# A change to a kernel

A Trainium2 kernel in raw Bass. Each change is traced through the code before it is run; then its result is given, and at the end why.

## The inputs

From the reference program:

~~~python
D_MODEL = 1024
BATCH = 1
SEQ = 512
DEPTH = 2
A_HEAD_DIM = 64
A_Q_HEADS = 8
A_KV_HEADS = 2
WINDOW = 128
ROPE_THETA = 10000.0
B_HEADS = 4
B_HEAD_DIM = 128
B_CONV = 4
B_CHUNK = 64
LRU_WIDTH = D_MODEL
LRU_BLOCKS = 4
LRU_CONV = 4
LRU_C = 8.0
D_FF = 4 * D_MODEL
A_Q_W = A_Q_HEADS * A_HEAD_DIM
A_KV_W = A_KV_HEADS * A_HEAD_DIM
B_W = B_HEADS * B_HEAD_DIM
HYB_SPLITS = (A_Q_W, A_KV_W, A_KV_W, 3 * B_W, B_W, B_HEADS, B_HEADS)
HYB_PROJ = A_Q_W + 2 * A_KV_W + 4 * B_W + 2 * B_HEADS
MIX_W = A_Q_W + B_W
N_HYB = (DEPTH + 1) // 2
N_REC = DEPTH // 2
DN_ALPHA = (2 * DEPTH) ** 0.25
DN_BETA = (8 * DEPTH) ** -0.25
LN_EPS = 1e-5
NORM_EPS = 1e-6
HEAD_DIM = 64
A_GROUPS = ((128, 1), (512, 4), (2048, 16))
A_HEADS_PER_GROUP = 4
A_HEADS = A_HEADS_PER_GROUP * len(A_GROUPS)
A_WIDTH = A_HEADS * HEAD_DIM
B_HEADS_2 = D_MODEL // HEAD_DIM
B_WIDTH = B_HEADS_2 * HEAD_DIM
N_A = DEPTH // 2
N_B = DEPTH - N_A
D_FF_2 = 2816
CONV_W = 3
ROPE_DIM = HEAD_DIM // 4
BLK = 128
def setup_inputs(seed=0):
    out = dict(first_inputs(seed))
    for name, value in second_inputs(seed + 1).items():
        if name != "x":
            out[name + "_2"] = value
    return out
def setup_inputs(seed=0):
    import zlib
    import numpy as np
    out = dict(_drawn_inputs(seed))
    spreads = {}
    factors = {'hyb_sinks': 26.336,
     'hyb_a_log': 3.104,
     'hyb_norm_w': 23.337,
     'rec_b_a': 51.386,
     'rec_b_x': 8.0,
     'conv_b_2': 4.932}
    for name, (base, spread) in spreads.items():
        noise = np.random.default_rng([zlib.crc32(name.encode()), seed]).standard_normal(out[name].shape)
        drawn = base * np.exp(spread * noise) if base else spread * noise
        out[name] = __import__('jax').numpy.asarray(drawn.astype(out[name].dtype))
    for name, factor in factors.items():
        out[name] = (out[name] * factor).astype(out[name].dtype)
    return out
~~~

## The kernel

This version passes the check below. Parts that the changes do not touch are left out, as marked.

~~~python
import numpy as np
# ... lines 2 to 7 stand in the diff
ACT = mybir.ActivationFunctionType
ALU = mybir.AluOpType
AXX = mybir.AxisListType.X
T = 512
ALPHA = 4 ** 0.25
# ... lines 13 to 25 left out
SMALL = ["ident", "onesd", "ones", "rot1", "rot2", "causal"]
# ... lines 27 to 29 left out
    at, out = 0, {}
# ... lines 31 to 66 left out
class Signal:
    def __init__(self, sem):
        self.sem, self.n, self.value = sem, 0, {}
    def at(self, key, by=1):
        self.n += by
        self.value[key] = self.n
        return self.sem, by
    def at_all(self, keys):
        self.n += len(keys)
        for key in keys:
            self.value[key] = self.n
        return self.sem, len(keys)
class Lane:
    def __init__(self, e):
        self.e, self.met = e, {}
    def wait_ge(self, signal, key):
        if self.e is COUNT:
            return
        value = signal.value[key]
        if self.met.get(signal, 0) < value:
            self.met[signal] = value
            self.e.wait_ge(signal.sem, value)
class Count:
    def then_inc(self, sem, by):
        return self
# ... lines 92 to 97 left out
def build_program(nc, D):
    with ExitStack() as ctx:
# ... lines 100 to 102 left out
        def signal(name):
            signals.append(Signal(ctx.enter_context(nc.semaphore("s_" + name))))
            return signals[-1]
        WH = sb("WH", [128, NW, 1024], R)
        with nc.sbuf_tensor("WL", [128, NW, 1024], R) as WL:
# ... lines 108 to 110 left out
        with nc.sbuf_tensor("XH", [128, 8, T], R) as XH, nc.sbuf_tensor("XL", [128, 8, T], R) as XL:
            pass
        XF = sb("XF", [128, 16, T])
        Y = sb("Y", [128, 8, T])
        TM = sb("TM", [128, 8, T])
        with nc.sbuf_tensor("H", [128, 32, T], R) as H:
            pass
        AR = sb("AR", [128, 32, T])
        CST = sb("CST", [128, len(SMALL) * 128])
        COL = sb("COL", [128, 256])
# ... lines 121 to 123 left out
        PS = [ctx.enter_context(nc.psum_tensor(f"ps{i}", [128, T], F)) for i in range(8)]
        cst = {n: CST[:, 128 * i:128 * i + 128] for i, n in enumerate(SMALL)}
        ident, ones, onesd = cst["ident"], cst["ones"], cst["onesd"]
        EPS5, EPS6 = COL[:, 254:255], COL[:, 255:256]
        S1, S2, RS = TM[:, 0, :], TM[:, 1, :], TM[:, 2, :]
        XHS, XLS = [XH[:, k, :] for k in range(8)], [XL[:, k, :] for k in range(8)]
        Yf = Y[:, :, :].rearrange("p a b -> p (a b)")
# ... lines 131 to 136 left out
        def c_of(base, at, name, lo=0, hi=128):
            a, k = at[name]
            return base[lo:hi, a:a + k]
        def c0(name, lo=0, hi=128):
            return c_of(Yf, at0, name, lo, hi)
        def c2(name, lo=0, hi=128):
            return c_of(ARf[:, 18 * T:], at2, name, lo, hi)
        def f32(ap):
            return ap.bitcast(F)
        def sl(i):
            return AR[:, i, :]
        def run(steps, n=None):
            while n is None or n > 0:
                if next(steps, "end") == "end":
                    break
                n = None if n is None else n - 1
        PLAN = plan_units()
        UNIT = {}
        for u, (name, at, kb) in enumerate(PLAN):
# ... lines 156 to 163 left out
        def split_hi(act, upto):
            for u in range(act.units, min(upto, len(PLAN))):
                n, s = PLAN[u][2] * 128, u % NW
                act.wait_ge(raw[s], u)
                act.e.activation(WH[:, s, 0:n], RAW[:, s, 0:n], ACT.Copy).then_inc(*w_hi.at(u))
            act.units = max(act.units, min(upto, len(PLAN)))
        def split_lo(dve, upto):
            for u in range(dve.units, min(upto, len(PLAN))):
                n, s = PLAN[u][2] * 128, u % NW
                dve.wait_ge(w_hi, u)
                dve.e.tensor_tensor(WL[:, s, 0:n], RAW[:, s, 0:n], f32(WH[:, s, 0:n]), ALU.subtract).then_inc(*w_lo.at(u))
            dve.units = max(dve.units, min(upto, len(PLAN)))
        def split_for(split, lane, us, i, beside=0):
# ... lines 177 to 179 left out
        def split_last(split, lane, us, m, beside, last=True):
# ... lines 181 to 184 left out
        def claim(pe, b):
            for taken, key in pe.until.pop(b, []):
                pe.wait_ge(taken, key)
# ... lines 188 to 193 left out
        def unit(pe, u, b, xh, xl, ready, fill=None):
            kb = PLAN[u][2]
            claim(pe, b)
            pe.wait_ge(w_lo, u)
            for k in range(kb):
                pe.wait_ge(*ready[k])
                mm = three(pe, PS[b][:, :], u, k, xh[k], xl[k], k == 0, k == kb - 1)
                if k == kb - 1:
                    mm.then_inc(*unit_done.at(u))
                if fill:
                    fill(k)
# ... lines 205 to 217 left out
        def unit_tok(pe, us, banks, ready, strided, fill=None):
            n = len(us)
            slots, w = sorted(u % NW for u in us), 128 * n
            slots = slice(slots[0], slots[-1] + 1, max(slots[-1] - slots[0], 1))
            for b in banks:
                claim(pe, b)
            for u in us:
                pe.wait_ge(w_lo, u)
            for t in range(4):
                c = w * (t % (4 // n))
                out = PS[banks[t * n // 4]][:, c:c + w]
                for k in range(8):
                    tk = slice(t, T, 4) if strided else slice(128 * t, 128 * t + 128)
                    wh = WH[:, slots, 128 * k:128 * k + 128]
                    wl = WL[:, slots, 128 * k:128 * k + 128]
                    pe.wait_ge(*ready[k])
                    pe.e.matmul(out, XH[:, k, tk], wh, start=k == 0, stop=False)
                    pe.e.matmul(out, XL[:, k, tk], wh, start=False, stop=False)
                    mm = pe.e.matmul(out, XH[:, k, tk], wl, start=False, stop=k == 7)
                    if t == 3 and k == 7:
                        mm.then_inc(*unit_done.at_all(us))
                    if fill and k % 2:
                        fill(4 * t + k // 2)
# ... lines 241 to 243 left out
        c_vec, c_cst, c_c0, c_c2 = signal("c_vec"), signal("c_cst"), signal("c_c0"), signal("c_c2")
        eps_set, const_b = signal("eps"), signal("const_b")
        x_hi, x_lo, x_mix, x_norm = signal("x_hi"), signal("x_lo"), signal("x_mix"), signal("x_norm")
        ev_act, ev_dve, act_own, dve_own = signal("ev_act"), signal("ev_dve"), signal("act_own"), signal("dve_own")
# ... lines 248 to 250 left out
        gate_act, gate_dve, gate_pool = signal("gate_act"), signal("gate_dve"), signal("gate_pool")
        cv_act, cv_dve = signal("cv_act"), signal("cv_dve")
        rp_in, rp_rot, rp_sin, rp_cos, rp_out = [signal("rp_" + n) for n in ("in", "rot", "sin", "cos", "out")]
        nm_sq, nm_sum, nm_ln, nm_rs, nm_out = [signal("nm_" + n) for n in ("sq", "sum", "ln", "rs", "out")]
        at_s, at_mx, at_m, at_x, at_r, at_n = [signal("at_" + n) for n in ("s", "mx", "m", "x", "r", "n")]
        at_t, at_e, at_o, at_out = [signal("at_" + n) for n in ("t", "e", "o", "out")]
        d_pe, d_act = [signal(f"d_pe{h}") for h in range(4)], [signal(f"d_act{h}") for h in range(4)]
        d_dve, d_pool = [signal(f"d_dve{h}") for h in range(4)], [signal(f"d_pool{h}") for h in range(4)]
        pe_own, pool_own = signal("pe_own"), signal("pool_own")
# ... lines 260 to 541 left out
        def norm_behind(pe, n):
            def behind(v, k):
                if (v, k) == (0, 1):
                    stats_pe(pe, n, 1, n < 4)
            return behind
        def squares_behind(pe, key):
            def behind(k):
                if k == 7:
                    squares_pe(pe, key)
# ... lines 551 to 579 left out
                dve.e.tensor_tensor(XL[:, m, :], X[:, m, :], f32(XH[:, m, :]), ALU.subtract).then_inc(*x_lo.at(("hyb", m)))
# ... lines 581 to 635 left out
        def rope_pe(pe, key, u, b, dst, rot):
            pe.until[b] = [(rp_in, key)]
            rope_rot_pe(pe, key, dst, rot)
        def rope_rot_pe(pe, key, dst, rot, b=6):
            claim(pe, b)
            pe.wait_ge(rp_in, key)
            pe.e.matmul(PS[b][:, :], rot, dst, start=True, stop=True).then_inc(*rp_rot.at(key))
            pe.until[b] = [(rp_sin, key)]
        def rope_act(act, key, u, b, dst, scale, view=lambda bank: bank):
# ... lines 645 to 649 left out
        def rope_dve(dve, key, dst, sin, tmp):
            dve.wait_ge(rp_rot, key)
            dve.e.tensor_tensor(tmp, PS[6][:, :], sin, ALU.mult).then_inc(*rp_sin.at(key))
            dve.wait_ge(rp_sin, key)
            dve.wait_ge(rp_cos, key)
            dve.e.tensor_tensor(dst, dst, tmp, ALU.add).then_inc(*rp_out.at(key))
# ... lines 656 to 708 left out
        def mlp_act(act, l):
            w1, w2 = UNIT[f"w1_{l}"], UNIT[f"w2_{l}"]
            for what, q in MLP_PARTS:
                o = 16 * (q % 2)
                for m in range(8):
                    if what == "up":
# ... lines 715 to 724 left out
                        act.e.activation(H[:, o + m, :], h, ACT.Copy).then_inc(*h_hi.at((l, q, m)))
# ... lines 726 to 730 left out
        def mlp_dve(dve, l, take):
            w1, w2 = UNIT[f"w1_{l}"], UNIT[f"w2_{l}"]
            for what, q in MLP_PARTS:
                o = 16 * (q % 2)
                for m in range(8):
                    if what == "up":
# ... lines 737 to 741 left out
                        dve.e.tensor_tensor(H[:, o + 8 + m, :], h, f32(H[:, o + m, :]), ALU.subtract).then_inc(*h_lo.at((l, q, m)))
# ... lines 743 to 800 left out
        def ffn_act(act, l, n):
            up = UNIT[f"up_{l}"]
            def finish(q, m):
# ... lines 804 to 810 left out
                act.e.activation(H[:, o + m, :], g, ACT.Copy).then_inc(*h_hi.at((l, "f", q, m)))
            for what, q in FFN_PARTS:
# ... lines 813 to 831 left out
                for m in range(8):
                    split_last(split_hi, act, dn, m, 0, q == 2)
                    if q == 0:
                        act.wait_ge(unit_done, dn[m])
                        act.e.activation(Y[:, m, :], PS[m % 4][:, :], ACT.Copy).then_inc(*ev_act.at(dn[m]))
# ... lines 837 to 839 left out
        def ffn_dve(dve, l, n, take):
# ... lines 841 to 850 left out
            def finish(q, m):
# ... lines 852 to 858 left out
                dve.e.tensor_tensor(H[:, o + 8 + m, :], g, f32(H[:, o + m, :]), ALU.subtract).then_inc(*h_lo.at((l, "f", q, m)))
            for what, q in FFN_PARTS:
                if what == "up":
                    for m in range(PARTS[q]):
                        for s in range(2):
# ... lines 864 to 870 left out
                            dve.e.tensor_tensor(TM[:, 6 + s, :], PS[b][:, :], RS, ALU.mult).then_inc(*f_u.at((l, q, m, s)))
# ... lines 872 to 921 left out
        def mix_y_take_act(act, name):
            us, banks = UNIT[name], OUT_BANKS[name]
            def take(m, v):
                c, b = cols(v), m - 4 if m > 3 else banks[m]
                act.wait_ge(*done_of(us[m], v))
                act.e.activation(Y[:, m, c], PS[b][:, c], ACT.Copy).then_inc(*ev_act.at(y_there(name)(m, v)[1]))
# ... lines 928 to 973 left out
            squares_end_act(act, n)
        QKV, Z, QA = [sl(i) for i in range(12)], [sl(12 + i) for i in range(4)], [sl(16 + i) for i in range(4)]
        KA, VA, GR, BR = sl(20), sl(21), sl(22), sl(23)
        GROW = [sl(24 + i)[32:36, :] for i in range(5)]
# ... lines 978 to 983 stand in the diff
            us, ready = UNIT["hyb"], ready_of("hyb")
            run(beside(pe, us[:2], (0, 1), XHS, XLS, ready))
            pe.until[0] = [(ev_act, us[0])]
            pe.until[1] = [(cv_dve, (("hyb", 0), 0))]
            for i in range(1, 12):
                b = (i + 1) % 4
                unit_or_done(pe, us[i + 1], b, i + 1 < 2, ready)
                pe.until[b] = [(cv_dve, (("hyb", i), 0))]
            pe.wait_ge(c_cst, 0)
            def norm(m):
                b = 4 + m % 2
                claim(pe, b)
                pe.wait_ge(nm_sq, m)
                pe.e.matmul(PS[b][:, :], ones, TM[:, 2 + m % 2, :], start=True, stop=True).then_inc(*nm_sum.at(m))
                pe.until[b] = [(nm_ln, m)]
            for i in range(4):
                b = (13 + i) % 4
                unit(pe, us[13 + i], b, XHS, XLS, ready)
# ... lines 1002 to 1025 stand in the diff
        def hybrid_in_act(act):
            us = UNIT["hyb"]
            act.wait_ge(c_vec, 0)
            act.wait_ge(eps_set, 0)
            split_for(split_hi, act, us, 0, 2)
            act.wait_ge(unit_done, us[0])
            act.e.activation(BR[0:4, :], PS[0][0:4, :], ACT.Sigmoid).then_inc(*gate_act.at("beta"))
            act.e.activation(GROW[0], PS[0][32:36, :], ACT.Identity, bias=vec("dtb", 0, 1, 32, 36)).then_inc(*ev_act.at(us[0]))
            def decay():
                tables(act)
                act.e.activation(COL[32:36, 200:201], vec("alog", 0, 1, 32, 36), ACT.Exp).then_inc(*gate_act.at("exp(a)"))
                yield from softplus_act(act, "g", GROW[0], GROW[0], GROW[1:5], (ev_act, us[0]))
                for _ in range(5):
                    yield
            rows = decay()
            for i in range(12):
                split_for(split_hi, act, us, i + 1, 2)
                w = lambda j, i=i: vec("hcw", 4 * i + j)
                conv_act(act, ("hyb", i), QKV[i], PS[(i + 1) % 4][:, :], w, 4, 0.0, us[i + 1])
                if i < 3:
                    act.wait_ge(cv_dve, (("hyb", i), 0))
                    act.e.activation(QKV[i], QKV[i], ACT.Silu).then_inc(*act_own.at(("silu", i)))
                else:
                    run(rows, 2)
            run(rows)
            for i in range(3, 12):
# ... lines 1052 to 1057 stand in the diff
                if m > 1:
                    act.wait_ge(nm_out, m - 2)
                act.e.activation(rs, PS[4 + m % 2][:, :], ACT.Ln, bias=EPS6).then_inc(*nm_ln.at(m))
                act.wait_ge(nm_ln, m)
                act.e.activation(rs, rs, ACT.Exp, scale=-0.5).then_inc(*nm_rs.at(m))
            def begin(m):
                act.wait_ge(act_own, ("silu", m))
                if m > 1:
                    act.wait_ge(nm_sum, m - 2)
                act.e.activation(TM[:, 2 + m % 2, :], QKV[m], ACT.Square).then_inc(*nm_sq.at(m))
            for i in range(4):
# ... lines 1069 to 1071 left out
                act.e.activation(Z[i], PS[b][:, :], ACT.Copy).then_inc(*ev_act.at(u))
                for m in norms_beside(i)[0]:
                    finish(m)
                for m in norms_beside(i)[1]:
                    begin(m)
            for i in range(5):
                split_for(split_hi, act, us, 17 + i)
                rope_act(act, ("hyb", i), us[17 + i], (17 + i) % 4, QKA[i], 0.125 if i < 4 else 1.0)
# ... lines 1080 to 1085 stand in the diff
            split_for(split_hi, act, us, 22)
            act.wait_ge(unit_done, us[22])
            act.e.activation(VA, PS[2][:, :], ACT.Copy).then_inc(*ev_act.at(us[22]))
            tables(act)
# ... lines 1090 to 1097 stand in the diff
            dve.wait_ge(c_cst, 0)
            split_for(split_lo, dve, us, 0, 2)
            def decay():
                yield from softplus_dve(dve, "g", GROW[0], GROW[0], GROW[1:5])
                dve.wait_ge(gate_act, "exp(a)")
                dve.wait_ge(gate_dve, ("g", "out"))
                dve.e.tensor_scalar(GROW[0], GROW[0], COL[32:36, 200:201], -1.0, ALU.mult, ALU.mult).then_inc(*gate_dve.at("log decay"))
                yield
                dve.wait_ge(gate_dve, "log decay")
                for c, gs in enumerate(CH):
                    dve.e.tensor_tensor_scan(GR[32:36, gs], ones[32:36, :], GROW[0][:, gs], 0.0, ALU.mult, ALU.add).then_inc(*gate_dve.at(("decay", c)))
                    yield
            rows = decay()
            for i in range(12):
                split_for(split_lo, dve, us, i + 1, 2)
                w = lambda j, i=i: vec("hcw", 4 * i + j)
                conv_dve(dve, ("hyb", i), QKV[i], PS[(i + 1) % 4][:, :], w, 4)
                if i >= 3:
# ... lines 1116 to 1121 stand in the diff
                    dve.e.scalar_tensor_tensor(QKV[m], QKV[m], 128 ** -0.5, TM[:, 4 + m % 2, :], ALU.mult, ALU.mult).then_inc(*nm_out.at(m))
                else:
                    dve.e.tensor_tensor(QKV[m], QKV[m], TM[:, 4 + m % 2, :], ALU.mult).then_inc(*nm_out.at(m))
            for i in range(4):
# ... lines 1126 to 1145 stand in the diff
        WIN = [(j, n) for j in range(4) for n in range(4)]
        def win_keys(s):
            _, n = WIN[s]
            return max(n - 1, 0), 128 * (n + 1 - max(n - 1, 0))
        def win_p(s, hp):
            return TM[:, s % 3, 256 * hp:256 * hp + win_keys(s)[1]]
        def win_pt(s, hp, x):
            return TM[:, 3 + s % 2, 256 * hp + 128 * x:256 * hp + 128 * x + 128]
        def win_cols(s, k):
            at = 10 * (s % 3) + 2 * k
            return COL[:, at:at + 2]
        def window_pe(pe):
# ... lines 1158 to 1170 left out
            def turn(s):
                if s:
                    pe.wait_ge(at_e, s - 1)
                else:
                    claim(pe, 6)
                for hp in range(2):
                    pe.wait_ge(at_n, (s, hp))
                    for x in range(win_keys(s)[1] // 128):
                        at = 256 * hp + 128 * x
                        mm = pe.e.transpose(PS[6][:, at:at + 128], win_p(s, hp)[:, 128 * x:128 * x + 128], ident)
                mm.then_inc(*at_t.at(s))
            def out(s):
                j, n = WIN[s]
# ... lines 1184 to 1190 stand in the diff
                for x in range(nk // 128):
                    for hp in range(2):
                        lo = 64 * hp
                        mm = pe.e.matmul(PS[7][lo:lo + 64, 128 * n:128 * n + 128], VA[:, 128 * (k0 + x) + lo:128 * (k0 + x) + lo + 64],
# ... lines 1195 to 1204 left out
        def window_dve(dve):
            for i in range(len(WIN) + 3):
# ... lines 1207 to 1220 left out
                    dve.wait_ge(at_mx, i)
                    dve.e.scalar_tensor_tensor(win_cols(i, 1), sinks, -1.0, win_cols(i, 0), ALU.mult, ALU.min).then_inc(*at_m.at(i))
                    dve.wait_ge(at_m, i)
                    dve.e.tensor_tensor(win_cols(i, 3), sinks, win_cols(i, 1), ALU.add).then_inc(*at_m.at((i, "sinks")))
# ... lines 1225 to 1231 stand in the diff
                if 0 <= i - 1 < len(WIN):
                    s = i - 1
                    act.wait_ge(at_r, (s, "1/l"))
                    for hp in range(2):
                        act.e.activation(win_p(s, hp), win_p(s, hp), ACT.Copy, scale=win_cols(s, 4)[:, hp:hp + 1]).then_inc(*at_n.at((s, hp)))
                if 0 <= i - 2 < len(WIN):
# ... lines 1238 to 1242 left out
                    act.e.activation(TM[:, 3 + s % 2, :].rearrange("p (a b) -> p a b", a=2)[:, :, 0:nk],
                                     PS[6][:, :].rearrange("p (a b) -> p a b", a=2)[:, :, 0:nk], ACT.Copy).then_inc(*at_e.at(s))
                if i < len(WIN):
# ... lines 1246 to 1248 left out
                    act.e.activation(win_cols(i, 3), win_cols(i, 3), ACT.Exp)
                    for hp in range(2):
                        act.e.activation(win_p(i, hp), PS[4 + hp][:, 0:win_keys(i)[1]], ACT.Exp, bias=win_cols(i, 1)[:, hp:hp + 1],
                                         accum_out=win_cols(i, 2)[:, hp:hp + 1]).then_inc(*at_x.at((i, hp)))
# ... lines 1253 to 1259 stand in the diff
        bgcol = COL[:, 64:80].rearrange("p (c h) -> p c h", c=4)
        spare = [sl(24 + i) for i in range(8)] + [TM[:, 5, :], TM[:, 6, :], TM[:, 7, :], Y[:, 7, :]]
        def by4(t):
            return t.rearrange("p (c i) -> p c i", c=4)
# ... lines 1264 to 1279 left out
        def delta_pe(pe, h):
            P, Q, K, V, a_, c_, d_, e_, f_ = delta_tiles(h)
            did, dve, act, pool = d_pe[h], d_dve[h], d_act[h], d_pool[h]
            def four(key, a, b):
                for gs in CH:
                    mm = pe.e.matmul(P[:, gs], a[:, gs], b[:, gs], start=True, stop=True)
                mm.then_inc(*did.at(key))
            def turn(key, a):
                for gs in CH:
                    mm = pe.e.transpose(P[:, gs], a[:, gs], ident)
                mm.then_inc(*did.at(key))
            def halves(key, a, b):
                for c in range(4):
                    for lo in (0, 64):
                        mm = pe.e.matmul(P[lo:lo + 64, 64 * c:64 * c + 64], a(c, lo), b(c, lo), start=True, stop=True)
                mm.then_inc(*did.at(key))
            def block(t, half=0):
                return lambda c, lo: t[lo:lo + 64, 256 * half + 64 * c:256 * half + 64 * c + 64]
# ... lines 1298 to 1308 stand in the diff
            yield
            pe.wait_ge(dve, "qk")
            four("kk", K, a_)
            yield
            pe.wait_ge(dve, "at")
# ... lines 1314 to 1319 left out
            halves("tf", block(e_, 1), lambda c, lo: ident[lo:lo + 64, lo:lo + 64])
# ... lines 1321 to 1369 left out
            pe.e.matmul(P, ones, a_, start=True, stop=True).then_inc(*did.at("n"))
            pe.until[h] = [(act, "ln")]
            yield
        def delta_act(act, h):
            P, Q, K, V, a_, c_, d_, e_, f_ = delta_tiles(h)
# ... lines 1375 to 1377 left out
            act.e.activation(c_, P, ACT.Exp).then_inc(*did.at("eg"))
            act.e.activation(gl, P[:, 127:T:128], ACT.Exp).then_inc(*did.at("gl"))
            act.e.activation(kt, kt, ACT.Exp).then_inc(*did.at("kt"))
            act.wait_ge(dve, "dm")
            act.e.activation(d_, d_, ACT.Exp).then_inc(*did.at("dc"))
# ... lines 1383 to 1387 left out
            act.e.activation(K, P, ACT.Copy).then_inc(*did.at("kc"))
# ... lines 1389 to 1391 left out
            act.e.activation(blocks(e_), P[:, 0:256], ACT.Copy).then_inc(*did.at("Tt0"))
# ... lines 1393 to 1406 left out
            act.e.activation(c_, P, ACT.Ln, bias=EPS6, scale=1.0 / 128).then_inc(*did.at("ln"))
            act.wait_ge(did, "ln")
            act.e.activation(c_, c_, ACT.Exp, scale=-0.5).then_inc(*did.at("rs"))
            yield
            act.wait_ge(pool, "y")
            act.e.activation(XH[:, 4 + h, :], e_, ACT.Copy).then_inc(*x_hi.at(("hwo", 4 + h)))
        def delta_dve(dve, h):
            P, Q, K, V, a_, c_, d_, e_, f_ = delta_tiles(h)
# ... lines 1415 to 1418 left out
            dve.e.tensor_tensor(by4(d_), by4(P), along(gcol, h), ALU.subtract).then_inc(*did.at("d0"))
# ... lines 1420 to 1423 left out
            dve.e.tensor_tensor(a_, K, P, ALU.mult).then_inc(*did.at("kb"))
# ... lines 1425 to 1427 left out
            dve.e.tensor_tensor(d_, P, d_, ALU.mult).then_inc(*did.at("qk"))
# ... lines 1429 to 1431 left out
            dve.e.tensor_tensor(c_, P, e_, ALU.mult).then_inc(*did.at("at"))
# ... lines 1433 to 1435 left out
            dve.e.tensor_tensor(by4(V), by4(P), along(bcol, h), ALU.mult).then_inc(*did.at("vb"))
# ... lines 1437 to 1442 left out
            dve.e.tensor_tensor(by64(blocks(e_, 1)), c0("idc")[:, None, :].broadcast_to([128, 4, 64]), by64(blocks(a_, 1)),
                                ALU.subtract).then_inc(*did.at("T0"))
            yield
            yield
            for lv in range(1, 6):
                dve.wait_ge(pe, ("y", lv))
                dve.e.tensor_tensor(by64(blocks(a_)), by64(P[:, 0:256]), level(lv), ALU.mult).then_inc(*did.at(("y", lv)))
# ... lines 1450 to 1455 left out
                dve.e.tensor_tensor(blocks(e_), blocks(e_), P[:, 0:256], ALU.subtract).then_inc(*did.at(("Tt", lv)))
# ... lines 1457 to 1459 left out
                dve.e.tensor_tensor(blocks(e_, 1), blocks(e_, 1), P[:, 0:256], ALU.subtract).then_inc(*did.at(("T", lv)))
                yield
            dve.wait_ge(pe, ("y", 6))
            dve.e.tensor_copy(a_[64:128, 0:256], P[64:128, 0:256]).then_inc(*did.at(("y", 6)))
# ... lines 1464 to 1466 left out
            dve.e.tensor_scalar(by4(f_[0:64, :])[:, :, 64:128], by64(P[0:64, 0:256]), -1.0, None, ALU.mult).then_inc(*did.at(("T", 6)))
            yield
            dve.wait_ge(pe, "w")
            dve.e.tensor_scalar(c_, P, -1.0, None, ALU.mult).then_inc(*did.at("nw"))
            yield
            for c, gs in enumerate(CH):
                so, sn, vn = delta_state(a_, c)
                dve.wait_ge(pe, ("u", c))
                dve.e.tensor_copy(vn, P[:, 0:128]).then_inc(*did.at(("v", c)))
                yield
                dve.wait_ge(pe, ("o", c))
                if c == 0:
                    dve.e.tensor_copy(sn, P[:, 128:256]).then_inc(*did.at(("S", c)))
                elif c < 3:
                    dve.wait_ge(act, "gl")
                    dve.wait_ge(did, ("S", c - 1))
                    dve.e.scalar_tensor_tensor(sn, so, gl[:, c:c + 1], P[:, 128:256], ALU.mult, ALU.add).then_inc(*did.at(("S", c)))
                dve.e.tensor_copy(Q[:, gs], P[:, 256:384]).then_inc(*did.at(("oc", c)))
# ... lines 1485 to 1489 left out
            dve.wait_ge(x_hi, ("hwo", 4 + h))
            dve.e.tensor_tensor(XL[:, 4 + h, :], e_, f32(XH[:, 4 + h, :]), ALU.subtract).then_inc(*x_lo.at(("hwo", 4 + h)))
        def delta_pool(pool, h):
            P, Q, K, V, a_, c_, d_, e_, f_ = delta_tiles(h)
# ... lines 1494 to 1496 left out
            pool.e.tensor_tensor(by4(d_), by4(d_), each(c0("mi")), ALU.mult).then_inc(*did.at("m1"))
            pool.wait_ge(did, "m1")
            pool.e.tensor_tensor(by4(e_), by4(d_), each(c0("ms")), ALU.mult).then_inc(*did.at("m2"))
# ... lines 1500 to 1534 left out
        def hybrid_mix_pe(pe):
            ahead = beside(pe, UNIT["hwo"][:3], OUT_BANKS["hwo"], XHS, XLS, ready_of("hwo"))
            def go(n):
                for hp in range(2):
                    pe.until.setdefault(4 + hp, [(at_x, (15, hp))])
                pe.until.setdefault(6, [(at_e, 15)])
                run(ahead, n)
            pe.wait_ge(act_own, "slide")
            pe.wait_ge(rp_out, ("hyb", 4))
# ... lines 1544 to 1550 stand in the diff
                          lambda n: split_hi(act, UNIT["hwo"][0] + AHEAD))
        def hybrid_mix_dve(dve):
            dve.wait_ge(gate_dve, "beta*g columns")
            hybrid_rounds([delta_dve(dve, h) for h in range(4)], window_dve(dve),
                          lambda n: split_lo(dve, UNIT["hwo"][0] + AHEAD))
        def hybrid_mix_pool(pool):
# ... lines 1557 to 1559 left out
            pool.wait_ge(gate_dve, "beta*g columns")
            pool.wait_ge(act_own, ("z", 3))
# ... lines 1562 to 1570 left out
        def recurrent_pe(pe):
# ... lines 1572 to 1578 left out
            for half in range(2):
                for which in range(2):
                    u = rwg[2 * half + which]
                    pe.wait_ge(w_lo, u)
                    for mo in range(4):
# ... lines 1584 to 1591 left out
                        else:
                            mm.then_inc(*pe_own.at(("gate", which, m)))
# ... lines 1594 to 1598 left out
        def recurrent_act(act):
# ... lines 1600 to 1609 left out
            for half in range(2):
                for which in range(2):
                    u = rwg[2 * half + which]
                    split_hi(act, u + AHEAD)
                    for mo in range(4):
# ... lines 1615 to 1617 left out
                        else:
                            act.wait_ge(pe_own, ("gate", which, m))
# ... lines 1620 to 1622 left out
            def gate(m):
                split_hi(act, rin[8 + m] + AHEAD)
                act.wait_ge(unit_done, rin[8 + m])
                act.e.activation(GA[m], PS[m % 4][:, :], ACT.Copy).then_inc(*ev_act.at(rin[8 + m]))
            def decay(m):
# ... lines 1628 to 1631 left out
                act.e.activation(RA[m], RA[m], ACT.Exp, scale=NL[:, m:m + 1]).then_inc(*r_a.at(m))
# ... lines 1633 to 1651 left out
            for i in range(8):
                act.wait_ge(r_y if i < GATED_ON_POOL else dve_own, ("gated", i))
                act.e.activation(XH[:, i, :], XR[i], ACT.Copy).then_inc(*x_hi.at(("rwo", i)))
# ... lines 1655 to 1657 left out
        def x_split_act(act, m):
            act.wait_ge(cv_dve, (("rec", m), 0))
            act.e.activation(H[:, 16 + m, :], XR[m], ACT.Copy).then_inc(*x_hi.at(("gate", m)))
        def x_split_dve(dve, m):
            dve.wait_ge(x_hi, ("gate", m))
            dve.e.tensor_tensor(H[:, 24 + m, :], XR[m], f32(H[:, 16 + m, :]), ALU.subtract).then_inc(*g_x.at(m))
        def recurrent_dve(dve):
            rin, rwg = UNIT["rin"], UNIT["rwg"]
            dve.e.tensor_scalar(COL[:, 8:16], vec("lam", 0, 8), -1.0, None, ALU.mult).then_inc(*gate_dve.at("-lam"))
# ... lines 1667 to 1680 left out
            def decay(m):
# ... lines 1682 to 1686 left out
            def gated(m):
                if m >= GATED_ON_POOL:
                    dve.wait_ge(r_g, m)
                    dve.wait_ge(r_h, m)
                    dve.e.tensor_tensor(XR[m], XR[m], GA[m], ALU.mult).then_inc(*dve_own.at(("gated", m)))
# ... lines 1692 to 1701 left out
            for i in range(9):
                m = i - 1
                if 0 <= m:
                    dve.wait_ge(x_hi, ("rwo", m))
                    dve.e.tensor_tensor(XL[:, m, :], XR[m], f32(XH[:, m, :]), ALU.subtract).then_inc(*x_lo.at(("rwo", m)))
# ... lines 1707 to 1808 left out
        def dil_steps_pe(pe):
            pe.wait_ge(act_own, "masks")
# ... lines 1811 to 1860 left out
        def dilated_in_pe(pe):
# ... lines 1862 to 1865 left out
            def fill(i, k):
                if (i, k) == (4, 1):
                    squares_pe(pe, "ln")
                if k in {3: (), 4: (2, 4, 6), 5: (1, 4)}.get(i, (3,)) and rope_mid:
                    rope_rot_pe(pe, *rope_mid.pop(0))
                if (i, k) == (7, 6):
                    norm_columns_pe(pe)
                if k == 5 and i >= 14:
                    turn_values_pe(pe, i - 12)
                if i >= 5:
                    run(steps, 1)
# ... lines 1877 to 1901 left out
        def turn_values_pe(pe, jb):
# ... lines 1903 to 1905 left out
            for n in range(4):
                gs = slice(128 * n, 128 * n + 128)
# ... lines 1908 to 1996 left out
        def dilated_in_dve(dve):
            us0, sin = UNIT["qkv"], c2("sin")
# ... lines 1999 to 2245 left out
        def fox_in_pe(pe):
# ... lines 2247 to 2253 left out
            for i, (us, banks, what, jb) in enumerate(KVF_UNITS):
                fill = (lambda k: run(steps, 1)) if i > 2 else None
# ... lines 2256 to 2362 left out
                dve.e.tensor_copy(PIECE[:, i, :], CR).then_inc(*gate_dve.at(("piece", i)))
                dve.wait_ge(gate_dve, ("piece", i))
                if i < 2:
                    dve.e.tensor_tensor(CR, CR, PIECE[:, i, :], ALU.subtract).then_inc(*gate_dve.at(("rest", i)))
                    dve.wait_ge(gate_dve, ("rest", i))
        def fox_in_dve(dve):
# ... lines 2369 to 2374 left out
            for m in range(8):
                dve.wait_ge(x_hi, ("kvf", m))
                dve.e.tensor_tensor(XL[:, m, :], GAINED[m], f32(XH[:, m, :]), ALU.subtract).then_inc(*x_lo.at(("kvf", m)))
# ... lines 2378 to 2392 left out
        def fox_in_pool(pool):
            pool.wait_ge(unit_done, UNIT["dn6_0"][-1])
            pool.e.memset(ONEB, 1.0).then_inc(*pool_own.at("ones"))
            for i in range(3):
                pool.wait_ge(gate_dve, ("piece", i))
# ... lines 2398 to 2400 left out
        def fox_mix_pe(pe):
# ... lines 2402 to 2406 left out
            for u, b, jb in zip(us, OUT_BANKS["wob"], (6, 7, None)):
                claim(pe, b)
                pe.wait_ge(w_lo, u)
                for k in range(6):
                    pe.wait_ge(x_lo, ("wob", k))
# ... lines 2412 to 2415 left out
            for k in (6, 7):
                for u, b in zip(us, OUT_BANKS["wob"]):
                    pe.wait_ge(x_lo, ("wob", k))
# ... lines 2419 to 2610 left out
def shape_constants():
# ... lines 2612 to 2630 left out
    def tables(half, theta):
        inv = (f(theta) ** (-np.arange(half, dtype=f) / f(half))).astype(f)
        ang = (np.arange(T, dtype=f)[:, None] * inv[None, :]).astype(f)
        cos, sin = np.ones((64, T), f), np.zeros((64, T), f)
# ... lines 2635 to 2647 left out
    row, col = idx[:, None] % 64, np.arange(64)[None, :]
    lv = []
    for l in range(6):
        j, i = (row, col) if l == 0 else (col, row)
        b = 1 << l
        lv.append(((i // (2 * b) == j // (2 * b)) & (i // b % 2 == 1) & (j // b % 2 == 0)).astype(f))
    lv = np.concatenate(lv, 1)
    idc = (row == col).astype(f)
    sel = np.zeros((128, 4, 128), f)
    sel2 = np.zeros((128, 2, 128), f)
# ... lines 2658 to 2663 stand in the diff
    cos, sin = tables(8, 500000.0)
    c2 = dict(cos=cos, sin=sin, dil1=dil1, dil3=dil3, sel2=sel2.reshape(128, -1))
    return small, *(np.ascontiguousarray(np.concatenate([c[n] for n, _ in parts], 1), dtype=f)
                    for c, parts in ((c0, C0), (c2, C2)))
def kernel(**inputs):
    import numpy as _np
    import concourse.bacc as _bacc
    from concourse import mybir as _mybir
    from concourse.bass_utils import run_bass_kernel_spmd as _run
    I = {k: _np.asarray(v) for k, v in inputs.items()}
    f = _np.float32
    def units(w, kb=8):
        K, N = w.shape
# ... lines 2677 to 2720 left out
    def at(v, lo):
        out = _np.zeros((128, 1), f)
        out[lo:lo + v.shape[0], 0] = v
        return out
    V = dict(
# ... lines 2726 to 2744 left out
~~~

## The check

Each version is built for the chip and then run in the instruction-level simulator with its race detector on. The run must end, and the outputs must be finite and agree with the reference within bounds. A version can fail by a data race, a semaphore race, a deadlock, NaN or inf, wrong values, a read of memory that it has not written, or a refusal by the build. The simulator fills memory that was never written with NaN and refuses most reads of bytes that still belong to an earlier tile.

## Change 1, to the kernel above

~~~diff
--- before.py
+++ after.py
@@ -2,6 +2,7 @@
 import concourse.bass as bass
 from concourse import mybir
 from contextlib import ExitStack
+from itertools import chain
 F = mybir.dt.float32
 R = mybir.dt.float32r
 B16 = mybir.dt.bfloat16
@@ -978,6 +979,11 @@
         CH = [slice(128 * c, 128 * c + 128) for c in range(4)]
         QKA = QA + [KA]
         slide = c0("cos").bitcast(B16)[:, 0:256]
+        PIECES = Yf[:, 2560:3072].bitcast(B16)
+        GP, BP, PICK = PIECES[:, 0:512], PIECES[:, 512:1024], Yf[:, 3072:3328].bitcast(B16)
+        GREST, GPIECE = GROW[1], GROW[2].bitcast(B16)[:, 0:512]
+        BREST, BPIECE = sl(25)[0:4, :], sl(26)[0:4, :].bitcast(B16)[:, 0:512]
+        hyb_pieces = signal("hyb_pieces")
         def norms_beside(i):
             return [m for m in (2 * i - 2, 2 * i - 1) if 0 <= m < 8], [m for m in (2 * i, 2 * i + 1) if m < 8]
         def hybrid_in_pe(pe):
@@ -1002,24 +1008,33 @@
                 pe.until[b] = [(ev_act, us[13 + i])]
                 for m in norms_beside(i)[0]:
                     norm(m)
+            def columns():
+                claim(pe, 7)
+                pe.wait_ge(gate_dve, ("decay", 3))
+                pe.wait_ge(gate_act, "beta")
+                for c, gs in enumerate(CH):
+                    pe.e.matmul(PS[7][:, 4 * c:4 * c + 4], GR[32:36, gs], ident[32:36, 32:36], start=True, stop=True)
+                    mm = pe.e.matmul(PS[7][:, 16 + 4 * c:20 + 4 * c], BR[0:4, gs], ident[0:4, 0:4], start=True, stop=True)
+                mm.then_inc(*pe_own.at("columns"))
+                pe.until[7] = [(gate_dve, "columns")]
+            def rotate(i):
+                rope_rot_pe(pe, ("hyb", i), QKA[i], cst["rot1"])
+            def behind(i):
+                def fill(k):
+                    if k == 3 and i:
+                        rotate(i - 1)
+                    if k == 3 and i == 0:
+                        columns()
+                return fill
             for i in range(5):
                 b = (17 + i) % 4
-                unit(pe, us[17 + i], b, XHS, XLS, ready)
-                rope_pe(pe, ("hyb", i), us[17 + i], b, QKA[i], cst["rot1"])
+                unit(pe, us[17 + i], b, XHS, XLS, ready, behind(i))
+                pe.until[b] = [(rp_in, ("hyb", i))]
                 if i == 0:
                     for m in norms_beside(4)[0]:
                         norm(m)
-            unit_tok(pe, us[22:], (2,), ready, False)
+            unit_tok(pe, us[22:], (2,), ready, False, lambda k: rotate(4) if k == 5 else None)
             pe.until[2] = [(ev_act, us[22])]
-            claim(pe, 0)
-            claim(pe, 1)
-            pe.wait_ge(gate_dve, ("decay", 3))
-            pe.wait_ge(gate_act, "beta")
-            for c, gs in enumerate(CH):
-                pe.e.matmul(PS[0][:, 4 * c:4 * c + 4], GR[32:36, gs], ident[32:36, 32:36], start=True, stop=True)
-                mm = pe.e.matmul(PS[1][:, 4 * c:4 * c + 4], BR[0:4, gs], ident[0:4, 0:4], start=True, stop=True)
-            mm.then_inc(*pe_own.at("columns"))
-            pe.until[0] = pe.until[1] = [(gate_dve, "columns")]
         def unit_or_done(pe, u, b, done, ready):
             if not done:
                 unit(pe, u, b, XHS, XLS, ready)
@@ -1052,6 +1067,8 @@
                 act.wait_ge(cv_dve, (("hyb", i), 0))
                 act.e.activation(QKV[i], QKV[i], ACT.Silu).then_inc(*act_own.at(("silu", i)))
             tables(act)
+            act.wait_ge(c_c0, 0)
+            act.e.activation(PICK, c0("sel"), ACT.Copy).then_inc(*act_own.at("pick"))
             def finish(m):
                 rs = TM[:, 4 + m % 2, :]
                 act.wait_ge(nm_sum, m)
@@ -1080,6 +1097,9 @@
                 if i == 0:
                     for m in norms_beside(4)[0]:
                         finish(m)
+                if i == 1:
+                    act.wait_ge(gate_dve, "g columns")
+                    act.e.activation(COL[:, 64:80], COL[:, 32:48], ACT.Exp).then_inc(*gate_act.at("columns"))
             for i in range(4):
                 act.wait_ge(ev_act, us[13 + i])
                 act.e.activation(Z[i], Z[i], ACT.Silu).then_inc(*act_own.at(("z", i)))
@@ -1090,8 +1110,6 @@
             act.wait_ge(rp_out, ("hyb", 4))
             act.wait_ge(rp_cos, ("hyb", 4))
             act.e.activation(slide, c0("slide"), ACT.Copy).then_inc(*act_own.at("slide"))
-            act.wait_ge(gate_dve, "g columns")
-            act.e.activation(COL[:, 64:80], COL[:, 32:48], ACT.Exp).then_inc(*gate_act.at("columns"))
         def hybrid_in_dve(dve):
             us = UNIT["hyb"]
             dve.wait_ge(c_vec, 0)
@@ -1116,6 +1134,27 @@
                     run(rows, 2)
             run(rows)
             dve.wait_ge(c_c0, 0)
+            def pieces(key, out, at, row, rest, piece, ready):
+                p0, p1, p2 = at
+                dve.wait_ge(pool_own, "no pieces")
+                dve.wait_ge(*ready)
+                dve.e.tensor_copy(out[p0:p0 + 4, :], row).then_inc(*dve_own.at((key, "piece 0")))
+                yield
+                dve.wait_ge(dve_own, (key, "piece 0"))
+                dve.e.tensor_tensor(rest, row, out[p0:p0 + 4, :], ALU.subtract).then_inc(*dve_own.at((key, "rest 0")))
+                yield
+                dve.wait_ge(dve_own, (key, "rest 0"))
+                dve.e.tensor_copy(piece, rest).then_inc(*dve_own.at((key, "piece 1")))
+                dve.e.tensor_copy(out[p1:p1 + 4, :], rest).then_inc(*dve_own.at((key, "moved")))
+                yield
+                dve.wait_ge(dve_own, (key, "moved"))
+                dve.e.tensor_tensor(rest, rest, piece, ALU.subtract).then_inc(*dve_own.at((key, "rest 1")))
+                yield
+                dve.wait_ge(dve_own, (key, "rest 1"))
+                dve.e.tensor_copy(out[p2:p2 + 4, :], rest).then_inc(*hyb_pieces.at(key))
+                yield
+            cut = chain(pieces("b", BP, (0, 32, 64), BR[0:4, :], BREST, BPIECE, (gate_act, "beta")),
+                        pieces("g", GP, (32, 0, 64), GR[32:36, :], GREST, GPIECE, (gate_dve, ("decay", 3))))
             def finish(m):
                 dve.wait_ge(nm_rs, m)
                 if m < 4:
@@ -1126,20 +1165,25 @@
                 split_for(split_lo, dve, us, 13 + i)
                 for m in norms_beside(i)[0]:
                     finish(m)
+                run(cut, 3)
+            run(cut)
             for i in range(5):
                 split_for(split_lo, dve, us, 17 + i)
-                rope_dve(dve, ("hyb", i), QKA[i], c0("sin"), TM[:, 6 + i % 2, :])
+                if i:
+                    rope_dve(dve, ("hyb", i - 1), QKA[i - 1], c0("sin"), TM[:, 6 + (i - 1) % 2, :])
                 if i == 0:
+                    dve.wait_ge(pe_own, "columns")
+                    dve.e.tensor_copy(COL[:, 32:64], PS[7][:, 0:32]).then_inc(*gate_dve.at_all(("g columns", "columns")))
                     for m in norms_beside(4)[0]:
                         finish(m)
+                if i == 2:
+                    dve.wait_ge(gate_act, "columns")
+                    dve.wait_ge(gate_dve, "columns")
+                    dve.e.tensor_tensor(COL[:, 64:80], COL[:, 64:80], COL[:, 48:64], ALU.mult).then_inc(*gate_dve.at("beta*g columns"))
             split_for(split_lo, dve, us, 22)
-            dve.wait_ge(pe_own, "columns")
-            dve.e.tensor_copy(COL[:, 32:48], PS[0][:, 0:16]).then_inc(*gate_dve.at("g columns"))
-            dve.e.tensor_copy(COL[:, 48:64], PS[1][:, 0:16]).then_inc(*gate_dve.at("columns"))
-            dve.wait_ge(gate_act, "columns")
-            dve.wait_ge(gate_dve, "columns")
-            dve.e.tensor_tensor(COL[:, 64:80], COL[:, 64:80], COL[:, 48:64], ALU.mult).then_inc(*gate_dve.at("beta*g columns"))
+            rope_dve(dve, ("hyb", 4), QKA[4], c0("sin"), TM[:, 6, :])
         def hybrid_in_pool(pool):
+            pool.e.memset(Yf[:, 2560:3072], 0.0).then_inc(*pool_own.at("no pieces"))
             pool.wait_ge(c_c0, 0)
             for i in range(5):
                 rope_pool(pool, ("hyb", i), QKA[i], c0("cos"))
@@ -1184,7 +1228,7 @@
                 k0, nk = win_keys(s)
                 if n == 0:
                     if j:
-                        pe.wait_ge(x_lo, ("hwo", j - 1))
+                        pe.wait_ge(at_out, j - 1)
                     else:
                         claim(pe, 7)
                 pe.wait_ge(at_e, s)
@@ -1225,7 +1269,7 @@
                 if 0 <= i - 3 and WIN[i - 3][1] == 3:
                     j = WIN[i - 3][0]
                     dve.wait_ge(x_hi, ("hwo", j))
-                    dve.e.tensor_tensor(XL[:, j, :], PS[7][:, :], f32(XH[:, j, :]), ALU.subtract).then_inc(*x_lo.at(("hwo", j)))
+                    dve.e.tensor_tensor(XL[:, j, :], QA[j], f32(XH[:, j, :]), ALU.subtract).then_inc(*x_lo.at(("hwo", j)))
                 yield
         def window_act(act):
             for i in range(len(WIN) + 3):
@@ -1253,7 +1297,9 @@
                 if 0 <= i - 3 and WIN[i - 3][1] == 3:
                     j = WIN[i - 3][0]
                     act.wait_ge(at_o, i - 3)
-                    act.e.activation(XH[:, j, :], PS[7][:, :], ACT.Copy).then_inc(*x_hi.at(("hwo", j)))
+                    act.e.activation(QA[j], PS[7][:, :], ACT.Copy).then_inc(*at_out.at(j))
+                    act.wait_ge(at_out, j)
+                    act.e.activation(XH[:, j, :], QA[j], ACT.Copy).then_inc(*x_hi.at(("hwo", j)))
                 yield
         gcol = COL[:, 32:48].rearrange("p (c h) -> p c h", c=4)
         bcol = COL[:, 48:64].rearrange("p (c h) -> p c h", c=4)
@@ -1298,11 +1344,12 @@
             def decays(c, lo):
                 return c_[lo:lo + 64, 128 * c + lo:128 * c + lo + 64]
             claim(pe, h)
-            pe.wait_ge(gate_dve, ("decay", 3))
-            pe.e.matmul(P, c0("sel", 32, 36)[:, 128 * h:128 * h + 128], GR[32:36, :], start=True, stop=True).then_inc(*did.at("g"))
+            pe.wait_ge(act_own, "pick")
+            pe.wait_ge(hyb_pieces, "g")
+            pe.e.matmul(P, PICK[:, 128 * h:128 * h + 128], GP, start=True, stop=True).then_inc(*did.at("g"))
             yield
             pe.wait_ge(act, "gl")
-            pe.e.matmul(P, c0("sel", 0, 4)[:, 128 * h:128 * h + 128], BR[0:4, :], start=True, stop=True).then_inc(*did.at("b"))
+            pe.e.matmul(P, PICK[:, 128 * h:128 * h + 128], BP, start=True, stop=True).then_inc(*did.at("b"))
             yield
             pe.wait_ge(dve, "kb")
             four("kq", K, Q)
@@ -1544,7 +1591,7 @@
             pe.wait_ge(ev_act, UNIT["hyb"][22])
             pe.wait_ge(nm_out, 7)
             hybrid_rounds([delta_pe(pe, h) for h in range(4)], window_pe(pe), go)
-            pe.until[7] = [(x_lo, ("hwo", 3))]
+            pe.until[7] = [(at_out, 3)]
             return ahead
         def hybrid_mix_act(act):
             hybrid_rounds([delta_act(act, h) for h in range(4)], window_act(act),
@@ -2658,6 +2705,7 @@
     for h in range(4):
         sel[h, h, :] = 1
         sel[32 + h, h, :] = 1
+        sel[64 + h, h, :] = 1
         sel2[h, h // 2, 64 * (h % 2):64 * (h % 2) + 64] = 1
     cos, sin = tables(32, 10000.0)
     c0 = dict(cos=cos, sin=sin, mi=mi, ms=ms, lv=lv, idc=idc, sel=sel.reshape(128, -1), slide=slide)
~~~

### Trace

1. The diff, in order.
- Import of `chain`.
- New names: `PIECES` = `Yf[:, 2560:3072]` as bf16, `PICK` = `Yf[:, 3072:3328]` as bf16, scratch in `GROW[1]`, `GROW[2]` and in partitions 0:4 of `sl(25)`, `sl(26)`, and signal `hyb_pieces`.
- PE: `columns()` moves into the unit at `us[17]` and writes bank 7 instead of banks 0 and 1. Rotations move into the next unit, the last into `unit_tok`.
- ACT: writes `PICK`, and the exponent of the g columns moves to i == 1.
- DVE: `pieces` splits rows in three, the rope is delayed by one, one copy fills `COL[:, 32:64]`, and the product moves to i == 2.
- Pool: memset of `Yf[:, 2560:3072]`.
- Window: the output goes from bank 7 into `QA[j]`, then `XH` and `XL`; signal `at_out`.
- Delta: the "g" and "b" matmuls use `PICK` with `GP` and `BP`.
- Host: `sel[64 + h, h, :] = 1`.

2. Does the new storage hit the constants in `Yf`? The c0 names are cos 512, sin 512, mi and ms 128 each by their use over four 128-blocks, lv 6*64 = 384, idc 64, sel 512 and slide 256, in all 2496 columns. The pieces begin at 2560 and end at 3072, `PICK` ends at 3328, and the spare `Y[:, 7, :]` begins at 3584. They are disjoint. 512 fp32 words give 1024 bf16 elements, split 512 and 512; 256 words give the 512 of sel.

3. Are all 128 partitions of `GP` and `BP` written before PE reads them? Pool's memset writes them and posts "no pieces". DVE runs `dve.wait_ge(pool_own, "no pieces")`, writes four rows at 0, 32 and 64, and posts `hyb_pieces`: b gives 1, g gives 2. PE waits for "g", hence 2, before either use. `PICK` is read after `pe.wait_ge(act_own, "pick")`, and ACT wrote it after `c_c0`. Every byte has an ordered writer.

4. Are the split values right? For b: piece 0 goes to partition 0, and rest = row - piece 0 after a wait. Piece 1 goes to `BPIECE` and to partition 32. The second subtraction waits on "moved", a later value of `dve_own` than "piece 1", so both copies are done before `rest` is rewritten. Piece 2 goes to 64. For g the places are 32, 0, 64. Both SBUF inputs of each subtraction start in quadrant 0 for b and quadrant 1 for g, so the quadrant condition in the Trainium skill's "VectorE: DVE Perf Modes" does not arise. Sel has ones at h, 32 + h and 64 + h, so the product sums the three pieces for head h. Other rows are zero in sel's columns for head h.

5. Does the generator finish? Each `pieces` yields five times, ten in all. Calls of `run(cut, 3)` take 3, 3, 3 and then the last one and the end. `run(cut)` meets an exhausted chain and breaks. g waits on `("decay", 3)`, which `run(rows, 2)` issued earlier on DVE.

6. Can the moved rope deadlock? First trip: PE in unit 17 at k = 3 runs `columns()`, which needs decay 3 and beta, both issued earlier. DVE splits unit 17 before it waits on `pe_own` "columns". By i = 1 DVE has split unit 18, and `rope_dve(0)` waits for the rotation that PE issues in unit 18 after `rp_in` 0, posted by ACT's previous trip. At i = 2 DVE waits for `gate_act` "columns"; ACT issues it after `rope_act(1)`, which needs only unit 18 done. At i = 4 `rope_dve(3)` needs the rotation inside unit 21. In `unit_tok`, `4 * t + k // 2` equals 5 at t = 1, k = 3, so `rotate(4)` is issued once. DVE has already split unit 22 before `rope_dve(4)`. Bank 6 is guarded by `rp_sin`. No cycle appears. The temporary alternates 6, 7, 6, 7, 6, matching `TM[:, 6, :]` for key 4.

7. Are the columns laid out and signalled properly? PE writes g at 4c and b at 16 + 4c. DVE copies 0:32 to `COL[:, 32:64]`, which is gcol then bcol. `at_all` raises the count by 2 and gives both keys the final value. ACT writes 64:80 after "g columns", and DVE multiplies after both waits.

8. The window path: is `QA[j]` still needed when ACT overwrites it? `at_o` for n = 3 follows all scores of block j, because each output depends on its transposed probabilities. ACT then waits `at_out` before reading `QA[j]` into XH, and DVE reads after `x_hi`. Bank 7 now has ACT as its only reader, so PE's wait on `at_out` j - 1 covers the next block, and `until[7]` covers the last. At j = 0, `claim(pe, 7)` collects the columns copy. Any other users of integer keys on `at_out` would be in omitted lines.

9. What do the column matmuls do to bank 7? The lines are `matmul(PS[7][:, 4 * c:4 * c + 4], GR[32:36, gs], ident[32:36, 32:36], start=True...)` and `matmul(PS[7][:, 16 + 4 * c:20 + 4 * c], BR[0:4, gs], ident[0:4, 0:4], start=True...)`. Nothing accumulates, so clearing bits with `start` loses no data, and the columns are disjoint. Is the bank safe all the same?

10. The operands start at partitions 32 and 0, hence row tiles 32 and 0. Both outputs cover all 128 partitions. The loop issues eight, alternating the row tile: c = 0 writes columns 0:4 and 16:20, c = 1 writes 4:8 and 20:24, c = 3 writes 12:16 and 28:32. No wait stands between any two. The Trainium skill's "PSUM — Partial Sum Buffer" states that different row tiles must not access one bank at once, that software must keep them apart, and that two such writes to one bank and quadrant raised a collision at four or more fp32 columns. Each matmul here writes exactly four.

11. Does PE order close this? Matmuls start and complete in program order, but "TensorE: Matmul & The Clock Gate" in the Trainium skill describes matmuls on different row groups as overlapping, starting about 4 ns apart. Order of start is not exclusion. The removed block put the g result in `PS[0]` and the b result in `PS[1]`, so this overlap could not share a bank. `halves` also mixes rows 0 and 64 in one bank, but its outputs lie in different quadrants. The old "g" and "b" delta matmuls shared P and had an ACT wait between them. Nothing closes the new pair.

12. Weighed: storage, splitting, rope order, columns and window reuse are covered by quoted waits. The remaining fault is the unordered pair of row tiles on bank 7, met in the first `columns()` call. Whether the check models row-tile overlap inside one engine is the uncertainty; if it does, it should report a PSUM bank conflict, and if not, the values should agree. The forecast is a bank conflict.

Verdict before the run: it fails with a data race (chance of passing: 42 in 100).

### Result

The version failed with a data race.

~~~text
PsumBankConflict: PSUM bank conflict (core 0): PE WRITE(ps7) and the earlier PE WRITE(ps7) both use PSUM bank 7, partitions 0-31, and nothing orders them: the earlier instruction is PE instruction #427 and engine PE is only synchronized with PE instructions through #388. PSUM collision: two Tensor Engine matmuls from different row tiles (stationary operands at SBUF partitions 32 and 0, tiling mode 32x128) write the same PSUM bank quadrant (partitions 0-127 and 0-127) without ordering. The PE array runs different row tiles of one tiling mode concurrently; on trn2 this is NRT error 1004 (PSUM_COLLISION) at 4 or more fp32 columns per matmul and silently wrong sums at 1-2 columns.
Prior Instruction I-1326 :  PE Matmult wait:S[s_gate_act]>=1 out=[dt.float32@ps7_set:[[512, 128], [1, 4]]] in=[dt.float32@CST_set+24608:[[768, 4], [1, 4]], dt.float32@AR_set+535552:[[16384, 4], [1, 128]]] start_tensor_calc=True stop_tensor_calc=True tile_size=(32, 128) tile_position=(32, 0) 
Current Instruction I-1327 :  PE Matmult out=[dt.float32@ps7_set+16:[[512, 128], [1, 4]]] in=[dt.float32@CST_set:[[768, 4], [1, 4]], dt.float32@AR_set+11776:[[16384, 4], [1, 128]]] start_tensor_calc=True stop_tensor_calc=True tile_size=(32, 128) tile_position=(0, 0) 
  Fi
~~~

## Trying a fix

Step 10 found this fault. I-1326 is the c = 0 g matmul at tile position (32, 0); I-1327 is the b matmul at (0, 0), 16 bytes further into ps7. PE #427 lies beyond the synchronized #388. The message's tail is cut. The row groups need a completed wait between them.

~~~diff
--- before.py
+++ after.py
@@ -1014,5 +1014,8 @@
                 pe.wait_ge(gate_act, "beta")
                 for c, gs in enumerate(CH):
-                    pe.e.matmul(PS[7][:, 4 * c:4 * c + 4], GR[32:36, gs], ident[32:36, 32:36], start=True, stop=True)
+                    mm = pe.e.matmul(PS[7][:, 4 * c:4 * c + 4], GR[32:36, gs], ident[32:36, 32:36], start=True, stop=True)
+                mm.then_inc(*pe_own.at("g columns"))
+                pe.wait_ge(pe_own, "g columns")
+                for c, gs in enumerate(CH):
                     mm = pe.e.matmul(PS[7][:, 16 + 4 * c:20 + 4 * c], BR[0:4, gs], ident[0:4, 0:4], start=True, stop=True)
                 mm.then_inc(*pe_own.at("columns"))
~~~

All four g matmuls now precede one completion wait, and all four b matmuls follow it, so the row tiles cannot overlap in bank 7. Columns stay disjoint, and "columns" still counts the last b matmul. The wait depends only on earlier PE work, so it cannot form a cycle. The main risk is a fault hidden behind this first report, especially the reused `QA[j]` or left-out keys of `at_out`. Chance of passing: 80 in 100.

The patched version passed the check.

The run confirms that completing the four `GR` matmuls before the four `BR` ones clears the conflict; the patched version was not run on a chip. This is a cure: it gives up the overlap of the two row tiles and keeps one bank and one copy. The cause's "16 bytes further" is wrong: `ps7_set+16` counts fp32 elements, as `16 + 4 * c` shows at c = 0, so it is 64 bytes. The feared faults in `QA[j]` and `at_out` did not appear. The printed lines show no other place to mend.

## Why change 1 failed

The deciding rule is in the message and in the Trainium skill's page on PSUM: different row tiles of one tiling mode run concurrently and must not write one bank quadrant together, unless software orders them. Before the change, separate banks for the `GR` and `BR` results protected these lines. The skill page reports error 1004 measured at four or more columns, so a chip would be harmed too.

The trace in hindsight. The forecast was right. Step 10 decided it, and step 11 showed why queue order does not close it. The message settles step 12's doubt whether the check models row tiles within one engine. Step 2's total of 2496 columns infers widths from uses, since the list `C0` is left out. Step 6 rests partly on the omitted body of `split_for`, and step 8 on omitted window lines. The trace named no second fault and the run showed none; the patched version keeps the piece, window and delta changes.

To carry over. When matmuls are merged into one PSUM bank, compare the start partitions of their SBUF operands: different row tiles of one tiling mode need a completed wait or an explicit drain between them, or separate banks or quadrants, even where their columns are disjoint.
